# A change to a kernel

A Trainium2 kernel in raw Bass. Each change is traced through the code before it is run; then its result is given, and at the end why.

## The inputs

From the reference program:

~~~python
D_MODEL = 1024
BATCH = 1
SEQ = 512
DEPTH = 1
MEM_LEN = 256
RMS_EPS = 1e-6
RW_HEADS = 8
RW_HEAD_DIM = 64
RW_WIDTH = RW_HEADS * RW_HEAD_DIM
DECAY_LORA = 64
AAA_LORA = 64
LNX_EPS = 64e-5
L2_EPS = 1e-12
SW_HEADS = 8
SW_KV_HEADS = 2
SW_GROUP = SW_HEADS // SW_KV_HEADS
SW_HEAD_DIM = 64
SW_WIDTH = SW_HEADS * SW_HEAD_DIM
SW_KV_WIDTH = SW_KV_HEADS * SW_HEAD_DIM
WINDOW = 128
BLOCK = 128
ROPE_THETA = 10000.0
NEG_INF = -1e30
X_HEADS = 4
X_HEAD_DIM = 128
X_WIDTH = X_HEADS * X_HEAD_DIM
N_BRANCHES = 3
IN_SPLITS = (RW_WIDTH, RW_WIDTH, RW_WIDTH, DECAY_LORA, AAA_LORA, RW_WIDTH,
             SW_WIDTH, SW_KV_WIDTH, SW_KV_WIDTH, SW_WIDTH,
             X_WIDTH, X_WIDTH,
             N_BRANCHES * D_MODEL)
IN_WIDTH = sum(IN_SPLITS)
N_MEM = 256
A_HEADS = 8
HEAD_DIM = 64
A_WIDTH = A_HEADS * HEAD_DIM
IDX_HEADS = 4
IDX_DIM = 64
TOPK_MAX = 256
Q_BLOCK = 128
B_GROUPS = 8
B_WIDTH = D_MODEL - A_WIDTH
CONV_B_WIDTH = 31
MIX_WIDTH = A_WIDTH + B_WIDTH
D_FF = 2816
def setup_inputs(seed=0):
    out = dict(first_inputs(seed))
    for name, value in second_inputs(seed + 1).items():
        if name != "x":
            out[name + "_2"] = value
    return out
def setup_inputs(seed=0):
    import zlib
    import numpy as np
    out = dict(_drawn_inputs(seed))
    spreads = {}
    factors = {'mem_norm_g': 8.0,
     'w2': 3.443,
     'a0': 2.819,
     'k_k': 3.345,
     'lnx_g': 2.698,
     'lnx_b': 8.0,
     'q_norm_g': 8.0,
     'k_norm_g': 8.0,
     'sinks': 8.0,
     'xq_norm_g': 8.0,
     'xk_norm_g': 8.0,
     'norm_mix_g_2': 3.431,
     'conv_b_b_2': 3.574,
     'ln_b_g_2': 5.698,
     'ln_b_b_2': 7.142,
     'norm_cross_g_2': 8.0,
     'norm_mem_g_2': 8.0,
     'norm_ffn_g_2': 3.988,
     'ffn_conv_b_2': 6.032,
     'norm_final_g_2': 2.952}
    for name, (base, spread) in spreads.items():
        noise = np.random.default_rng([zlib.crc32(name.encode()), seed]).standard_normal(out[name].shape)
        drawn = base * np.exp(spread * noise) if base else spread * noise
        out[name] = __import__('jax').numpy.asarray(drawn.astype(out[name].dtype))
    for name, factor in factors.items():
        out[name] = (out[name] * factor).astype(out[name].dtype)
    return out
~~~

## The kernel

This version passes the check below. Parts that the changes do not touch are left out, as marked.

~~~python
import math
from contextlib import ExitStack
import numpy as np
import concourse.bass as bass
from concourse import mybir
P = 128
T = 512
NT = T // P
D = 1024
KD = D // P
M = 256
HD = 64
# ... lines 13 to 15 left out
TAPS, FTAPS = 31, 3
# ... lines 17 to 20 left out
MASKED = -1e30
# ... lines 22 to 43 left out
def constants():
# ... lines 45 to 49 left out
    row, col = i[:, None], i[None, :]
# ... lines 51 to 85 left out
    after = np.where(col > row, MASKED, 0.0)
# ... lines 87 to 92 left out
        self.sem, self.n = sem, 0
# ... lines 94 to 96 left out
def build(nc, xt, memt, mem2t, weights, cols_d, cst_d, wa2_d, pos_d, pos2_d, out_d):
# ... lines 98 to 102 left out
    ADD, SUB, MUL, MAX, MIN = ALU.add, ALU.subtract, ALU.mult, ALU.max, ALU.min
    with ExitStack() as ctx:
# ... lines 105 to 168 left out
        mem2 = take(KD, M)
        k2, v2 = take(KD, M), take(2, D)
        mix = take(8, T)
# ... lines 172 to 193 left out
        def col(name, i=0, n=1, of=cols):
            o, m = COLS[name]
            assert i + n <= m
            return of[:, o + i:o + i + n]
# ... lines 198 to 200 left out
        def tok(t, n=P):
            return slice(t * n, (t + 1) * n)
# ... lines 203 to 227 left out
        block1_done, glu_ready, glu_used, u_ready = (signal(n) for n in ("block1_done", "glu_ready", "glu_used", "u_ready"))
        rel_ready, rel_used = signal("rel_ready"), signal("rel_used")
        tap_ready, tap_added, squares_ready = signal("tap_ready"), signal("tap_added"), signal("conv_squares_ready")
        conv_ready, mix_ready, conv_th = signal("conv_ready"), signal("mix_ready"), signal("conv_th")
# ... lines 232 to 240 left out
        def stage(name, *kinds):
            start[name] = len(groups)
            groups.extend(kinds)
        A8, V8, V4 = ("act", KD), ("dve", KD), ("dve", 4)
        EARLY, LATE = (4, 5), (0, 1, 2, 3, 6, 7)
        stage("attention operands", *[A8] * (8 + 10 + 8))
        stage("recurrence operands", *[A8] * 17)
        stage("gates early", *[A8, V4, A8, V4] * len(EARLY))
        stage("gates late", *[A8, V4, A8, V4] * len(LATE))
        stage("gates a", *[A8] * 8)
        stage("proj a", *[V4] * 8)
# ... lines 252 to 259 stand in the diff
        stage("ffn", V8, V8, *[A8] * (2 * FF - 2))
        stage("down", *[("dve", FF)] * 8)
        def reads(who, g):
            return sum(w == who for w, _ in groups[:g + 1])
        def through(stage_, n):
            done = 0
            while done < len(stage_) and 2 * n >= sum(b for _, b in stage_[:done + 1]):
                done += 1
            return done
        def stage_groups(name, after):
# ... lines 270 to 276 stand in the diff
        NPANEL = nblocks // PB
        GLU, FRONT, OUT2_CONV, OUT2 = 696, 760, 952, 984
# ... lines 279 to 294 left out
        for g, (_, n) in enumerate(groups):
            nb += n
            while len(last_user) < nb // PB:
                last_user.append(g + 1)
        def window_jobs():
            jobs = []
            for b in range(NT):
                for pair in range(4):
                    kv = pair // 2
                    k0 = max(b - 1, 0) * P
                    nk = (b + 1) * P - k0
                    score = [[(memq[64 * u_:64 * u_ + 64, pair, tok(b)], skd[64 * u_:64 * u_ + 64, kv, k0:k0 + nk])]
                             for u_ in range(2)]
                    pv = [(lambda o, u_=u_: o[64 * u_:64 * u_ + 64, 0:P],
                           [(sv[:, k0 // P + s, kv * HD:kv * HD + HD], lambda pt, s=s, u_=u_: pt[:, (2 * s + u_) * P:(2 * s + u_ + 1) * P])
                            for s in range(nk // P)]) for u_ in range(2)]
                    mask = con("causal", 1) if b == 0 else con("band", 0, 2 * P)
                    jobs.append((nk, HD ** -0.5, score, mask, col("sinks", 2 * pair, 2), pv,
                                 lambda o: o[:, 0:P], yb[:, pair, tok(b)], yb[:, pair, tok(b)]))
            return jobs
        def memory_jobs():
            jobs = []
            for hd in range(4):
                for j in range(2):
                    score = [[(xq[:, hd, tok(2 * j + u_)], km[:, hd, :])] for u_ in range(2)]
                    pv = [(lambda o: o[:, 0:2 * P],
                           [(vm[:, s, tok(hd)], lambda pt, s=s: pt[:, 2 * s * P:2 * (s + 1) * P]) for s in range(2)])]
                    dst = yc[:, hd, tok(j, 2 * P)]
                    jobs.append((M, P ** -0.5, score, None, None, pv, lambda o: o[:, 0:2 * P], dst, dst))
            return jobs
        def sparse_jobs():
            jobs = []
            for b in range(NT):
                nk = (b + 1) * P
                mask = con("causal", 1) if b == 0 else sel[:, b - 1, 0:nk]
                for pair in range(4):
                    for us in ([0, 1],) if b < 2 else ([0], [1]):
                        score = [[(q2[64 * u_:64 * u_ + 64, pair, tok(b)], kd[64 * u_:64 * u_ + 64, 0:nk])] for u_ in us]
                        n = len(us)
                        pv = [(lambda o, u_=u_: o[64 * u_:64 * u_ + 64, 0:P],
                               [(vwi[:, s, 0:HD], lambda pt, s=s, i=i, n=n: pt[:, (n * s + i) * P:(n * s + i + 1) * P])
                                for s in range(nk // P)]) for i, u_ in enumerate(us)]
                        lo, hi = 64 * us[0], 64 * us[-1] + 64
                        jobs.append((nk, HD ** -0.5, score, mask, None, pv, lambda o, lo=lo, hi=hi: o[lo:hi, 0:P],
                                     mix[lo:hi, pair, tok(b)], None))
            return jobs
        def cross_jobs():
            jobs = []
            for hd in range(4):
                for j in range(2):
                    score = [[(qc[:, 2 * hd + c, tok(2 * j + u_)], k2[:, 2 * hd + c, :]) for c in range(2)] for u_ in range(2)]
                    pv = [(lambda o, c=c: o[:, 2 * c * P:2 * (c + 1) * P],
                           [(v2[:, s, tok(2 * hd + c)], lambda pt, s=s: pt[:, 2 * s * P:2 * (s + 1) * P]) for s in range(2)])
                          for c in range(2)]
                    jobs.append((M, (2 * P) ** -0.5, score, None, None, pv,
                                 lambda o: o[:, :].rearrange("p (c t) -> p c t", c=2),
# ... lines 351 to 358 stand in the diff
            mm = nc.tensor.matmul
            bufs = {"att": (SP, PT), "sq": kk, "lo": sq}
# ... lines 361 to 372 left out
            def dense_bank():
                g = state["group"]
                if g >= 2:
                    who = groups[g - 2][0]
                    pe.wait_ge((dense_act if who == "act" else dense_dve).sem, reads(who, g - 2))
# ... lines 378 to 381 left out
            def dense_pairs(srcs, n=T):
                o = dense_bank()
                for c, src in enumerate(srcs):
                    last = mm(o[:, 0:n], weight(), src, start=c == 0, stop=c == len(srcs) - 1)
                    if c == len(srcs) - 1:
                        end_group(last)
                    if c % 2:
                        yield
            def dense(src, kt=KD, n=T):
                for _ in dense_pairs([src[:, c, :] for c in range(kt)], n):
# ... lines 392 to 409 left out
            def stream(list_of_srcs):
                for srcs in list_of_srcs:
                    yield from dense_pairs(srcs)
            def fill(work, pairs=1):
                for _ in range(pairs):
                    next(work, None)
            def finish(work):
                for _ in work:
                    pass
            def dense_tokens_pairs(src, tiles, n=P):
                o = dense_bank()
                w = [weight() for _ in range(KD)]
                for t in range(tiles):
                    for c in range(KD):
                        last = mm(o[:, t * n:(t + 1) * n], src[:, c, tok(t)], w[c][:, 0:n], start=c == 0, stop=c == KD - 1)
                        if t == tiles - 1 and c == KD - 1:
                            end_group(last)
                        if c % 4 == 3:
                            yield
            def dense_tokens(src, tiles, n=P):
                for _ in dense_tokens_pairs(src, tiles, n):
# ... lines 431 to 442 left out
            def take_pair(kind):
                _, _, read = rings[kind]
# ... lines 445 to 461 left out
                single("a", con("ones"), slot(0))
            def single(kind, lhsT, rhs, n=T):
# ... lines 464 to 470 stand in the diff
                    if i < n:
                        nk, _, score, *_ = jobs[i]
                        o = take_bank("v")
                        for u_, parts in enumerate(score):
                            if u_ and parts[0][0].base_partition() != score[0][0][0].base_partition():
                                other_rows(last)
# ... lines 477 to 483 stand in the diff
                        att["p"] += 1
                        pe.wait_ge(p_ready.sem, att["p"])
                        o = take_bank("a")
                        pbuf = bufs["att"][0][:, (att["p"] - 1) % 4]
                        for s in range(nk // P):
                            for u_ in range(U):
# ... lines 490 to 496 stand in the diff
                        pe.wait_ge(pt_ready.sem, att["pt"])
                        o = take_bank("o")
                        pt = bufs["att"][1][:, (att["pt"] - 1) % 2]
                        for view, parts in pv:
# ... lines 501 to 509 stand in the diff
            norm_sums(con("ones"), 1, KD)
            pe.wait_ge(norm_applied.sem, 1)
            for n in range(4):
                dense(mem, n=M)
# ... lines 514 to 524 left out
            fill(work, 8)
            norm_sums(con("head_ones"), 1, 1)
            fill(work, 4)
# ... lines 528 to 530 left out
            fill(work, 4)
# ... lines 532 to 535 left out
            fill(work, 4)
            norm_sums(con("ones"), 4, 1)
            fill(work, 8)
            norm_sums(con("ones"), 4, 1, M)
# ... lines 540 to 543 left out
            attention(window_jobs() + memory_jobs(), work)
# ... lines 545 to 551 left out
            for i in range(4):
                single("a", wa2[0:64, tok(i)], lwa[0:64, :])
                single("a", wa2[64:128, tok(i)], lwa[64:128, :])
                fill(work, 6)
# ... lines 556 to 561 left out
            for t in range(NT):
                for hb in range(2):
                    it = 2 * t + hb
                    heads = [(4 * hb + j, (4 * hb + j) // 2, 64 * (j % 2)) for j in range(4)]
                    def gram(o, slot_, lhs, rhs):
                        done = []
                        for j, (hd, i, p0) in enumerate(heads):
                            at = (2 * slot_ + j // 2) * P
                            done.append(mm(o[:, j % 2, at:at + P], lhs[p0:p0 + 64, i, tok(t)], rhs[p0:p0 + 64, i, tok(t)],
                                           start=True, stop=True))
                        return done[2:]
                    def chunk_gram(o, slot_, lhs, rhs):
                        done = []
                        for j, (hd, i, p0) in enumerate(heads):
                            at = (2 * slot_ + j // 2) * C
                            for c in range(2):
                                cols_ = tok(2 * t + c, C)
# ... lines 579 to 636 left out
                    for j, (hd, i, p0) in enumerate(heads):
                        last = mm(o[p0:p0 + 64, (j // 2) * P:(j // 2 + 1) * P], WU[:, j, 0:HD], RB[:, tok(j)], start=True, stop=True)
                    v_done.inc(last)
                    o = take_bank("v")
                    for j, (hd, i, p0) in enumerate(heads):
                        ov = o[p0:p0 + 64, (j // 2) * P:(j // 2 + 1) * P]
                        mm(ov, WU[:, j, HD:P], RB[:, tok(j)], start=True, stop=False)
                        last = mm(ov, vT[:, tok(hd, HD)], RK[:, tok(j)], start=False, stop=True)
                    v_done.inc(last)
                    o = take_bank("v")
                    for c in range(2):
# ... lines 648 to 650 left out
                        for j, (hd, i, p0) in enumerate(heads):
                            q0 = (c * 2 + j // 2) * HD
                            last = mm(o[p0:p0 + 64, q0:q0 + HD], WU[cr, j, 0:HD], bT[cr, tok(hd, HD)], start=True, stop=True)
                    v_done.inc(last)
                    o = take_bank("v")
                    for c in range(2):
# ... lines 657 to 659 left out
                        for j, (hd, i, p0) in enumerate(heads):
                            q0 = (c * 2 + j // 2) * HD
                            mm(o[p0:p0 + 64, q0:q0 + HD], bT[cr, tok(hd, HD)], WU[cr, j, HD:P], start=True, stop=False)
                            last = mm(o[p0:p0 + 64, q0:q0 + HD], kT[cr, tok(hd, HD)], vT[cr, tok(hd, HD)], start=False, stop=True)
                    v_done.inc(last)
                    fill(work, 2)
                pe.wait_ge(mn_ready.sem, 2 * (t + 1))
                for c in range(2):
# ... lines 668 to 673 left out
                    for hd in range(8):
                        i, p0 = hd // 2, 64 * (hd % 2)
                        last = mm(o[p0:p0 + 64, i * C:(i + 1) * C], s[p0:p0 + 64, i * HD:(i + 1) * HD],
                                  r[p0:p0 + 64, i, tok(cc, C)], start=True, stop=True)
                    v_done.inc(last)
                    if cc < 7:
                        o = take_bank("v")
                        for hd in range(8):
                            i, p0 = hd // 2, 64 * (hd % 2)
# ... lines 683 to 690 left out
            fill(work, 4)
# ... lines 692 to 695 left out
            for j in range(8):
                if j == 0:
                    pe.wait_ge(norm_applied.sem, 2 + 5 + 8 + 4 + 4)
                for _ in dense_pairs([ya[:, c, :] for c in range(4)]):
                    pass
            bufs.update(att=(SP2, PT2), sq=sq_hi2)
            for j in range(8):
                if j == 0:
                    pe.wait_ge(merged_ready.sem, 8)
                if j == 2:
                    norm_sums(con("ones"), 1, KD, M)
# ... lines 707 to 709 left out
            dense_tokens(h, NT, 68)
            work = stream([hs] * 12)
# ... lines 712 to 748 stand in the diff
                end_group(last)
            def conv_variance():
                o = dense_bank()
                for i in range(4):
# ... lines 753 to 760 stand in the diff
            for j in range(8):
                o = dense_bank()
                for c in range(KD):
                    last = mm(o[:, :], weight(), mix[:, (c + 4) % KD, :], start=c == 0, stop=c == KD - 1)
# ... lines 765 to 768 left out
            pe.wait_ge(dense_dve.sem, reads("dve", start["cross o"] - 1))
            pe.wait_ge(dense_act.sem, reads("act", start["cross o"] - 1))
            attention(cross_jobs())
# ... lines 772 to 787 left out
        def _(act):
# ... lines 789 to 794 left out
            st = {"dense": 0, "a": 0, "norm": 0, "th": 0, "p": 0, "pt": 0, "gate": 0, "tap": 0, "product": 0}
            mine = [g for g, (w, _) in enumerate(groups) if w == "act"]
# ... lines 797 to 799 left out
            def dense_in():
                g = mine[st["dense"]]
                act.wait_ge(dense_done.sem, g + 1)
                st["dense"] += 1
                return bank[g % 2]
# ... lines 805 to 808 left out
            def norms(srcs, tiles, ln_scale, eps, out_bias="zero", n=T, scales=None, refined=False, after=None, preload=False):
                act.wait_ge(norm_applied.sem, st["norm"])
                if preload:
                    nc.scalar.preload_act_table_set("natural_log_exp_and_others")
                for i, s in enumerate(srcs):
                    if after is not None:
                        act.wait_ge(dense_dve.sem, after + i + 1)
                    do(fn(slot(i)[:, 0:n], s, ACT.Square, scale=1.0 if scales is None else scales[i]),
                       sq_ready if after is None else square_ready)
# ... lines 818 to 825 left out
                st["norm"] += cnt
            def silu_in(dst):
                o = dense_in()
# ... lines 829 to 838 left out
            def copy_dense(dst, src, **kw):
                do(fn(dst, src, ACT.Copy, **kw), dense_act)
            def raw_tile(n):
                o = dense_in()
# ... lines 843 to 846 left out
            def gate():
                o = dense_in()
# ... lines 849 to 853 left out
            def read_through(reading, stage_, pairs):
                while reading["done"] < through(stage_, pairs):
# ... lines 856 to 867 stand in the diff
                        act.wait_ge(bias_ready.sem, st["p"])
                        s = (st["p"] - 1) % 4
                        sbuf = bufs["att"][0][:, s]
                        raw_scores = sbuf
                        if mask is None:
                            act.wait_ge(v_done.sem, v0 + i + 1)
                            raw_scores = bank[2 + (v0 + i) % 2]
                        for u_ in range(len(score)):
                            if sinks is not None:
                                do(fn(small[:, s, 6 + u_:7 + u_], sinks[:, u_:u_ + 1], ACT.Exp, bias=small[:, s, 2 + u_:3 + u_], scale=1.0))
                            do(fn(sbuf[:, u_ * nk:(u_ + 1) * nk], raw_scores[:, u_ * nk:(u_ + 1) * nk], ACT.Exp,
                                  bias=small[:, s, 2 + u_:3 + u_], scale=scale, accum_out=small[:, s, 4 + u_:5 + u_]),
                               exp_done if u_ == len(score) - 1 else act_chain)
                    if i >= 2:
                        nk, _, score, *_ = jobs[i - 2]
                        o = a_in()
                        st["pt"] += 1
                        if st["pt"] > 2:
                            act.wait_ge(o_done.sem, st["pt"] - 2)
# ... lines 887 to 894 stand in the diff
                a_read.n += 1
            act.dma_start(cols[:, :], cols_d).then_inc(cols_in.sem, 16)
# ... lines 897 to 903 left out
            norms([mem[:, i, :] for i in range(KD)], KD, 1.0 / D, col("eps6"), n=M)
# ... lines 905 to 909 left out
            for n in range(4):
                copy_dense(km[:, n, :], dense_in()[:, 0:M])
            for n in range(4):
                copy_dense(vm[:, :, tok(n)], dense_in()[:, 0:M].rearrange("p (s d) -> p s d", s=2))
            for n in range(4):
                copy_dense(memq[:, n], dense_in()[:, :])
            copy_dense(skn, dense_in()[:, :])
            copy_dense(sv, dense_in()[:, :].rearrange("p (s d) -> p s d", s=NT))
            for n in range(4):
                copy_dense(xq[:, n], dense_in()[:, :])
# ... lines 920 to 929 left out
            norms([km[:, i, :] for i in range(4)], 1, 1.0 / P, col("eps6"), n=M, refined=True)
            silu_in(yc[:, 3])
            act.wait_ge(raw_used.sem, 1)
            attention(window_jobs() + memory_jobs(), RECUR,
# ... lines 934 to 938 left out
            reading = {"done": 0, "todo": [gate] * (2 * len(EARLY))}
            for i in range(4):
# ... lines 941 to 953 left out
                read_through(reading, GEARLY, 6 * i)
            read_through(reading, GEARLY, 24)
            act.wait_ge(head_done.sem, 4)
            reading = {"done": 0, "todo": [gate] * (2 * len(LATE))}
            act.wait_ge(o_read.sem, 24)
            for t in range(NT):
                for hb in range(2):
                    it = 2 * t + hb
                    read_through(reading, GLATE, 9 * it)
# ... lines 963 to 970 left out
                    for l in range(1, 6):
# ... lines 972 to 978 left out
                        read_through(reading, GLATE, 9 * it + l)
# ... lines 980 to 984 left out
                    read_through(reading, GLATE, 9 * it + 6)
            read_through(reading, GLATE, 6 * 12)
# ... lines 987 to 990 left out
            for j in range(8):
                do(fn(gates_a[:, j, :], dense_in()[:, :], ACT.Tanh, scale=0.5), dense_act)
            bufs.update(att=(SP2, PT2), sq=sq_hi2)
            act.wait_ge(merged_ready.sem, 8)
            act.wait_ge(mem2_in.sem, 16)
            norms([mem2[:, i, :] for i in range(KD)], KD, 1.0 / D, col("eps6"), n=M)
            act.wait_ge(trig_ready.sem, 2)
            do(fn(trig[:, :, :], trig[:, :, :], ACT.Sin), sin_ready)
            norms([x[:, i, :] for i in range(KD)], KD, 1.0 / D, col("eps6"), after=reads("dve", start["w_out"] - 1))
            copy_dense(kraw, dense_in()[:, :])
            copy_dense(vwi, dense_in()[:, 0:NT * 68].rearrange("p (t d) -> p t d", t=NT))
            def glu_gate(i):
                if i >= 2:
                    act.wait_ge(u_ready.sem, i - 1)
                do(fn(thg[:, i % 2], dense_in()[:, :], ACT.Tanh, scale=0.5), dense_act)
            def glu_value(i):
# ... lines 1007 to 1013 stand in the diff
                        act.wait_ge(u_ready.sem, i + 1)
                        do(fn(mix[:, 4 + i, :], u[:, i, 0:T], ACT.Identity, bias=col("conv_b", i), scale=weight_))
                    else:
                        k = st["product"]
                        if k >= 4:
                            act.wait_ge(tap_added.sem, k - 3)
                        do(fn(cprod[:, k % 4], u[:, i, w:w + T], ACT.Copy, scale=weight_), tap_ready)
                        st["product"] += 1
                    st["tap"] += 1
                    n -= 1
            def relus(t):
                nk = (2 + t) * P
                for hd in range(4):
                    n = 4 * t + hd
                    o = a_in()
                    if n >= 2:
                        act.wait_ge(rel_used.sem, n - 1)
# ... lines 1031 to 1054 stand in the diff
                do(fn(slot(0), o[:, :], ACT.Ln, bias=col("eps6"), scale=1.0 / 512), dense_act)
# ... lines 1056 to 1069 stand in the diff
            attention(cross_jobs())
            norms([x[:, i, :] for i in range(KD)], KD, 1.0 / D, col("eps6"), after=reads("dve", start["cross o"] - 1), preload=True)
            act.wait_ge(ffn_c.sem, 1)
            for f in range(FF + 1):
                if 1 <= f < FF:
                    o = dense_in()
# ... lines 1076 to 1082 left out
                if 1 <= f < FF:
                    if f >= 2:
                        act.wait_ge(ffn_prod.sem, f - 1)
                    copy_dense(upr[:, f % 2], dense_in()[:, :])
            norms([x[:, i, :] for i in range(KD)], KD, 1.0 / D, col("eps6"), after=reads("dve", start["down"] - 1), preload=True)
        @block.vector
        def _(dve):
# ... lines 1090 to 1095 left out
            st = {"dense": 0, "v": 0, "gate": 0, "o": 0, "rinv": 0, "square": 0, "used": 0, "tap": 0, "att": 0, "exp": 0}
            mine = [g for g, (w, _) in enumerate(groups) if w == "dve"]
# ... lines 1098 to 1105 left out
            def ts(out, a, s1, s2, o0, o1, sig=dve_chain):
                do(V.tensor_scalar(out, a, s1, s2, o0, o1), sig)
            def ts1(out, a, s1, o0, sig=dve_chain):
                do(V.tensor_scalar(out, a, s1, None, o0), sig)
            def stt(out, a, s, b, o0, o1, sig=dve_chain):
                do(V.scalar_tensor_tensor(out=out, in0=a, scalar=s, in1=b, op0=o0, op1=o1), sig)
# ... lines 1112 to 1117 left out
            def dense_in():
                g = mine[st["dense"]]
                dve.wait_ge(dense_done.sem, g + 1)
                st["dense"] += 1
                return bank[g % 2]
            def gated(j, more):
# ... lines 1124 to 1127 left out
                o = dense_in()
                stt(tmp[:, 2] if more else partial[j], gt[n % 2], 1.0, o[:, :], ADD, MUL, dense_dve)
# ... lines 1130 to 1132 left out
            def read_through(reading, stage_, pairs):
                while reading["done"] < through(stage_, pairs):
                    f = reading["todo"].pop(0)
                    if f is not None:
                        f()
                    reading["done"] += 1
# ... lines 1139 to 1149 left out
            def rinv_refined(i, n=T):
# ... lines 1151 to 1154 left out
                ts(t, t, -0.5, 1.5, MUL, ADD)
                tt(t, t, y, MUL)
                return t
            def angles(src, name, sig, which):
# ... lines 1159 to 1163 left out
                for c in range(2):
                    ts(tmp[:, 2], tmp[:, 1], 1 / (2 * math.pi), 0.25 * c, MUL, ADD)
                    ts(tmp[:, 2], tmp[:, 2], ROUND, ROUND, ADD, SUB)
                    a = tmp[:, 1]
                    for part in TWO_PI:
                        stt(tmp[:, 3], tmp[:, 2], -part, a, MUL, ADD)
# ... lines 1170 to 1172 left out
                    ts(trig[:, c], tmp[:, 3], math.pi - 4e-7, -math.pi + 4e-7, MIN, MAX, sig if c else dve_chain)
            def apply_norm(g, n=T, tiles=KD, src=x, dst=h):
                ri = rinv_in(0, n)
                for i in range(tiles):
                    stt(dst[:, i, :], src[:, i, :], col(g, i), ri, MUL, MUL, h_ready if dst is h else dve_chain)
                signal_now(norm_applied)
            def scaled_start(dst0, dst1):
                ri = rinv_in(0)
                tt(dst0, dense_in()[:, :], ri, MUL, dense_dve)
# ... lines 1182 to 1185 left out
                o = dense_in()
# ... lines 1187 to 1194 left out
            def rope_dup(dst):
                o = v_in()
                tt(tmp[:, 0], o[:, :], trig[:, 1], MUL, v_read)
# ... lines 1198 to 1209 stand in the diff
                        w = U * nk
                        o = v_in()
                        s = st["att"] % 4
# ... lines 1213 to 1223 left out
                        else:
                            stt(mx, mx, scale, sinks, MUL, MAX)
                            ts1(nb_, mx, -1.0, MUL, bias_ready)
                    if 1 <= i <= n:
                        nk, scale, score, mask, sinks, *_ = jobs[i - 1]
# ... lines 1229 to 1241 left out
                    if i >= 4:
                        _, _, _, _, _, _, view, dst, gate = jobs[i - 4]
# ... lines 1244 to 1250 left out
                    if i in after:
                        after[i]()
                read_through(reading, stage_, 4 * len(stage_))
# ... lines 1254 to 1259 left out
            apply_norm("mem_norm_g", M, KD, mem, mem)
# ... lines 1261 to 1263 left out
            for i in range(4):
                ri = rinv_refined(i)
                stt(memq[:, i, :], memq[:, i, :], col("q_g"), ri, MUL, MUL, norm_applied)
                signal_now(rope_in)
            ri = rinv_refined(0)
            stt(skn, skn, col("k_g"), ri, MUL, MUL, norm_applied)
# ... lines 1270 to 1275 left out
            for i in range(4):
                ri = rinv_refined(i)
                stt(xq[:, i, :], xq[:, i, :], col("xq_g"), ri, MUL, MUL, norm_applied)
            for i in range(4):
                ri = rinv_refined(i, M)
                stt(km[:, i, :], km[:, i, :], col("xk_g"), ri, MUL, MUL, norm_applied)
# ... lines 1282 to 1297 left out
            reading = {"done": 0, "todo": gated_todo(EARLY)}
# ... lines 1299 to 1325 left out
            reading = {"done": 0, "todo": gated_todo(LATE)}
# ... lines 1327 to 1349 left out
            for t in range(NT):
# ... lines 1351 to 1396 left out
                for c in range(2):
                    cc = 2 * t + c
                    src = NN[:, c]
                    if cc:
                        o = v_in()
                        ys = rwy[:, :, tok(cc, C)]
# ... lines 1403 to 1410 left out
            read_through(reading, GLATE, 6 * 12)
            signal_now(lnx_ready)
            for i in range(4):
                o = v_in()
                stt(rwy[:, i, :], o[:, :], -1.0 / HD, rwy[:, i, :], MUL, ADD, v_read)
                signal_now(lnx_ready)
            bufs["lo"] = gn_sq
            for i in range(4):
                ri = rinv_in(i)
                stt(tmp[:, 0], rwy[:, i, :], col("lnx_g", i), ri, MUL, MUL)
                stt(tmp[:, 0], tmp[:, 0], col("lnx_b", i), bonus[:, i, :], ADD, ADD)
                tt(ya[:, i, :], tmp[:, 0], ya[:, i, :], MUL, norm_applied)
            bufs["lo"] = sq
            for j in range(8):
                dve.wait_ge(dense_act.sem, reads("act", start["gates a"] + j))
                o = dense_in()
                stt(tmp[:, 0], gates_a[:, j, :], 1.0, o[:, :], ADD, MUL, dense_dve)
                tt(merged[:, j, :], tmp[:, 0], partial[j], ADD, merged_ready)
            def add_tile(j, s=1.0):
                o = dense_in()
                stt(x[:, j, :], o[:, :], s, x[:, j, :], MUL, ADD, dense_dve)
# ... lines 1432 to 1439 left out
            for s in range(4):
                do(V.memset(u[:, s, 0:TAPS - 1], 0.0), u_zero if s == 3 else dve_chain)
            bufs.update(att=(SP2, PT2), sq=sq_hi2)
            for j in range(KD):
# ... lines 1444 to 1447 left out
                if j == 3:
                    dve.wait_ge(mem2_in.sem, 16)
                    apply_norm("norm_mem_g", M, KD, mem2, mem2)
# ... lines 1451 to 1463 left out
            for t in range(SEL):
                nk = (2 + t) * P
                for hd in range(4):
                    n = 4 * t + hd
                    dve.wait_ge(rel_ready.sem, n + 1)
                    w = vwi[:, 1 + t, HD + hd:HD + hd + 1]
                    if hd == 0:
                        ts1(sc[:, t, 0:nk], rel[:, n % 2, 0:nk], w, MUL, rel_used)
                    else:
# ... lines 1473 to 1479 stand in the diff
                    rope_dup(kd)
                for t in range(SEL):
                    nk = (2 + t) * P
                    do(V.max(max8[:, t, :], sc[:, t, 0:nk]))
                    do(V.match_replace(sc[:, t, 0:nk], max8[:, t, :], sc[:, t, 0:nk], TAKEN))
# ... lines 1485 to 1500 stand in the diff
                    stt(mix[:, 4 + i, :], o[:, :], -1.0 / 512, mix[:, 4 + i, :], MUL, ADD, conv_ready)
                signal_now(dense_dve)
            def conv_scale():
                ri = rinv_in(0)
                for i in range(4):
                    tt(mix[:, 4 + i, :], mix[:, 4 + i, :], ri, MUL, conv_ready)
            def conv_gate():
                for i in range(4):
# ... lines 1509 to 1517 stand in the diff
            add_dense("norm_ffn_g")
            do(V.memset(gpad[:, :, 0:FTAPS - 1], 0.0), ffn_c)
            scaled_start(gpad[:, 0, FTAPS - 1:T + FTAPS - 1], upr[:, 0])
            for f in range(FF + 1):
                if f < FF:
# ... lines 1523 to 1525 left out
                    ts(cv[:, s], gpad[:, s, 0:T], col("ffn_w", f * FTAPS), col("ffn_b", f), MUL, ADD)
                    stt(cv[:, s], gpad[:, s, 1:T + 1], col("ffn_w", f * FTAPS + 1), cv[:, s], MUL, ADD)
                    stt(cv[:, s], gpad[:, s, 2:T + 2], col("ffn_w", f * FTAPS + 2), cv[:, s], MUL, ADD, ffn_c)
                if f >= 1:
                    s = (f - 1) % 2
                    dve.wait_ge(ffn_th.sem, f)
                    stt(tmp[:, 0], thf[:, s], 1.0, cv[:, s], ADD, MUL)
# ... lines 1533 to 1539 left out
        def _(pool):
# ... lines 1541 to 1562 left out
            pool.dma_start(mem2, mem2t).then_inc(mem2_in.sem, 16)
            pool.wait_ge(u_zero.sem, 1)
            def glu(i):
                pool.wait_ge(glu_ready.sem, i + 1)
# ... lines 1567 to 1581 stand in the diff
                do(G.tensor_tensor(h[:, i, :], h[:, i, :], sq[:, 0, :], MUL), x_final_pool)
        @block.sync
        def _(sp):
# ... lines 1585 to 1598 left out
def kernel(**inputs):
    import concourse.bacc as bacc
    from concourse.bass_utils import run_bass_kernel_spmd
# ... lines 1602 to 1609 left out
    q, kp, vp, qip, kip, wip, glu = np.split(w_in2, np.cumsum([512, 64, 64, 256, 64, 4]), axis=1)
    pad = np.zeros((D, 60), np.float32)
    w_in2 = blocks(np.concatenate([q, kp, kip, qip, vp, wip, pad], 1))
    ga, gg = blocks(glu[:, :512]), blocks(glu[:, 512:])
# ... lines 1614 to 1624 left out
    w_out2 = blocks(a["w_out_2"][0])
# ... lines 1626 to 1651 left out
    put("conv_w", a["conv_b_w_2"][0].T.reshape(4, P, TAPS).transpose(1, 0, 2).reshape(P, -1))
    put("conv_b", per_feature(a["conv_b_b_2"][0]))
# ... lines 1654 to 1674 left out
~~~

## The check

Each version is built for the chip and then run in the instruction-level simulator with its race detector on. The run must end, and the outputs must be finite and agree with the reference within bounds. A version can fail by a data race, a semaphore race, a deadlock, NaN or inf, wrong values, a read of memory that it has not written, or a refusal by the build. The simulator fills memory that was never written with NaN and refuses most reads of bytes that still belong to an earlier tile.

## Change 1, to the kernel above

~~~diff
--- before.py
+++ after.py
@@ -252,8 +252,7 @@
         stage("w_out", *[V8] * 8)
         stage("index", V8, V8, A8, A8)
         stage("front", *[A8] * 12)
-        stage("cross kv", *[A8] * 16)
-        stage("conv norm", ("dve", 0), ("act", 0))
+        stage("cross kv", *[A8] * 12, ("dve", 0), A8, A8, ("act", 0), A8, A8)
         stage("w_out_2", *[V8] * 8)
         stage("cross q", V8, V8, *[A8] * 6)
         stage("cross o", *[V8] * 8)
@@ -270,7 +269,7 @@
             return groups[start[name]:start[after]]
         RECUR = stage_groups("recurrence operands", "gates early")
         GEARLY = stage_groups("gates early", "gates late")
-        CROSSKV = stage_groups("cross kv", "conv norm")
+        CROSSKV = stage_groups("cross kv", "w_out_2")
         GLATE = stage_groups("gates late", "gates a")
         nblocks = sum(n for _, n in groups)
         assert nblocks == weights.shape[0] * PB, (nblocks, weights.shape)
@@ -351,8 +350,14 @@
                                  oc[:, 2 * hd:2 * hd + 2, tok(j, 2 * P)], None))
             return jobs
         v_before = []
-        DVE_TILES = 1
-        POOL_TAPS = (TAPS - 1) * (4 - DVE_TILES)
+        SPLIT = 14
+        POOL_TAPS = TAPS - 1 + SPLIT - 1
+        def even_fills(i):
+            return 1, 1, 1
+        def sparse_fills(i):
+            return (1, 1, 1) if i < 13 else (1, 0, 1)
+        def issued(fills, i):
+            return sum(sum(fills(k)) for k in range(i + 1))
         block = ctx.enter_context(nc.Block())
         @block.tensor
         def _(pe):
@@ -464,7 +469,7 @@
                 o = take_bank(kind)
                 rings[kind][1].inc(mm(o[:, 0:n], lhsT, rhs, start=True, stop=True))
             att = {"p": 0, "pt": 0}
-            def attention(jobs, work=iter(()), fills=(1, 1, 1), after={}):
+            def attention(jobs, work=iter(()), fills=even_fills):
                 n = len(jobs)
                 v_before.append(state["v"])
                 for i in range(n + 3):
@@ -477,7 +482,7 @@
                             for c, (a, b) in enumerate(parts):
                                 last = mm(o[:, u_ * nk:(u_ + 1) * nk], a, b, start=c == 0, stop=c == len(parts) - 1)
                         v_done.inc(last)
-                    fill(work, fills[0])
+                    fill(work, fills(i)[0])
                     if 2 <= i <= n + 1:
                         nk, _, score, *_ = jobs[i - 2]
                         U = len(score)
@@ -490,7 +495,7 @@
                                 last = nc.tensor.transpose(o[:, (U * s + u_) * P:(U * s + u_ + 1) * P],
                                                            pbuf[:, u_ * nk + s * P:u_ * nk + (s + 1) * P], con("ident"))
                         a_done.inc(last)
-                    fill(work, fills[1])
+                    fill(work, fills(i)[1])
                     if i >= 3:
                         pv = jobs[i - 3][5]
                         att["pt"] += 1
@@ -501,9 +506,7 @@
                             for s, (vs, ps) in enumerate(parts):
                                 last = mm(view(o), vs, ps(pt), start=s == 0, stop=s == len(parts) - 1)
                         o_done.inc(last)
-                    fill(work, fills[2])
-                    if i in after:
-                        after[i]()
+                    fill(work, fills(i)[2])
             pe.wait_ge(ones_in.sem, 16)
             hs = [h[:, c, :] for c in range(KD)]
             norm_sums(con("ones"), 1, KD, M)
@@ -712,37 +715,32 @@
             pe.wait_ge(dense_dve.sem, reads("dve", start["index"] + 1))
             for i in range(2):
                 single("v", con("rot2"), qi[:, i, :])
-                fill(work, 2)
+            fill(work, 2)
             pe.wait_ge(dense_act.sem, reads("act", start["index"] + 2))
             single("v", con("dup1"), kraw)
             single("v", con("rot2dup1"), kraw)
-            fill(work, 4)
+            fill(work, 2)
             pe.wait_ge(rope_done.sem, 6 + 3)
             for t in range(SEL):
                 nk = (2 + t) * P
                 for hd in range(4):
                     p0 = 64 * (hd % 2)
                     single("a", qi[p0:p0 + 64, hd // 2, tok(1 + t)], kid[p0:p0 + 64, 0:nk], nk)
-                    fill(work)
-            fill(work, 12)
+                    fill(work, hd % 2)
+            fill(work, 22)
             pe.wait_ge(dense_act.sem, reads("act", start["front"] + 7))
             for i in range(4):
                 single("v", con("rot2"), q2[:, i, :])
-                fill(work, 2)
+                fill(work)
             single("v", con("dup0"), kraw)
-            fill(work, 2)
+            fill(work)
             single("v", con("rot2dup0"), kraw)
             finish(work)
             pe.wait_ge(rope_done.sem, 6 + 8)
             pe.wait_ge(norm_applied.sem, NA + 1)
-            def cross_kv():
-                for n in range(8):
-                    yield from dense_pairs([mem2[:, c, :] for c in range(KD)], M)
-                for n in range(8):
-                    yield from dense_tokens_pairs(mem2, 2)
             def conv_mean():
                 pe.wait_ge(tap_added.sem, POOL_TAPS)
-                pe.wait_ge(conv_ready.sem, DVE_TILES)
+                pe.wait_ge(conv_ready.sem, 3)
                 o = dense_bank()
                 for i in range(4):
                     last = mm(o[:, :], con("ones"), mix[:, 4 + i, :], start=i == 0, stop=i == 3)
@@ -753,8 +751,17 @@
                     pe.wait_ge(squares_ready.sem, i + 1)
                     last = mm(o[:, :], con("ones"), slot(i), start=i == 0, stop=i == 3)
                 end_group(last)
+            def cross_kv():
+                for n in range(8):
+                    yield from dense_pairs([mem2[:, c, :] for c in range(KD)], M)
+                for n in range(8):
+                    yield from dense_tokens_pairs(mem2, 2)
+                    if n == 3:
+                        conv_mean()
+                    if n == 5:
+                        conv_variance()
             work = cross_kv()
-            attention(sparse_jobs(), work, (1, 1, 2), {18: conv_mean, 21: conv_variance})
+            attention(sparse_jobs(), work, sparse_fills)
             finish(work)
             pe.wait_ge(mix_ready.sem, 4)
             pe.wait_ge(o_read.sem, state["o"])
@@ -856,12 +863,14 @@
                     if stage_[reading["done"]][0] == "act":
                         reading["todo"].pop(0)()
                     reading["done"] += 1
-            def attention(jobs, stage_=(), todo=(), rate=3, after={}):
+            def attention(jobs, stage_=(), todo=(), fills=even_fills, before={}):
                 n = len(jobs)
                 v0 = v_before.pop(0)
                 reading = {"done": 0, "todo": list(todo)}
                 for i in range(n + 2):
-                    read_through(reading, stage_, rate * (i - 1))
+                    if i in before:
+                        before[i]()
+                    read_through(reading, stage_, issued(fills, i - 2))
                     if i < n:
                         nk, scale, score, mask, sinks, *_ = jobs[i]
                         st["p"] += 1
@@ -887,8 +896,6 @@
                         w = len(score) * nk
                         do(fn(bufs["att"][1][:, (st["pt"] - 1) % 2, 0:w], o[:, 0:w], ACT.Copy), pt_ready)
                         a_read_inc()
-                    if i in after:
-                        after[i]()
                 read_through(reading, stage_, 4 * len(stage_))
             def a_read_inc():
                 act.sem_inc(a_read.sem, 1)
@@ -1007,7 +1014,7 @@
                 do(fn(ga[:, i % 2], dense_in()[:, :], ACT.Copy), glu_ready)
                 dense_act_inc()
             def taps(n):
-                while n and st["tap"] < TAPS * (4 - DVE_TILES):
+                while n and st["tap"] < TAPS + SPLIT:
                     i, w = divmod(st["tap"], TAPS)
                     weight_ = col("conv_w", i * TAPS + w)
                     if w == 0:
@@ -1031,24 +1038,25 @@
                     do(fn(rel[:, n % 2, 0:nk], o[:, 0:nk], ACT.Relu, scale=HD ** -0.5), rel_ready)
                     a_read_inc()
             glu_gate(0)
+            relus(0)
+            relus(1)
             glu_value(0)
-            relus(0)
+            relus(2)
             glu_gate(1)
-            relus(1)
+            taps(5)
             glu_value(1)
-            taps(4)
-            relus(2)
+            taps(5)
             for i in range(4):
                 copy_dense(q2[:, i], dense_in()[:, :])
-                taps(4)
+                taps(5)
             for i in range(2, 4):
                 glu_gate(i)
-                taps(4)
+                taps(5)
                 glu_value(i)
-                taps(4)
+                taps(5)
             def conv_squares():
                 for i in range(4):
-                    act.wait_ge(conv_ready.sem, DVE_TILES + i + 1)
+                    act.wait_ge(conv_ready.sem, 3 + i + 1)
                     do(fn(slot(i), mix[:, 4 + i, :], ACT.Square), squares_ready)
             def conv_rinv():
                 o = dense_in()
@@ -1056,14 +1064,14 @@
                 do(fn(slot(0), slot(0), ACT.Exp, bias=col("zero"), scale=-0.5), rinv_ready)
             def conv_tanh():
                 for i in range(4):
-                    act.wait_ge(conv_ready.sem, DVE_TILES + 4 + i + 1)
+                    act.wait_ge(conv_ready.sem, 3 + 4 + i + 1)
                     do(fn(tmp[:, i], mix[:, 4 + i, :], ACT.Tanh, bias=col("ln_b_b", i, of=half), scale=col("ln_b_g", i, of=half)), conv_th)
-            after = {i: (lambda: taps(4)) for i in range(18)}
-            after.update({20: conv_squares, 22: conv_rinv, 24: conv_tanh})
             attention(sparse_jobs(), CROSSKV,
                       [lambda n=n: copy_dense(k2[:, n, :], dense_in()[:, 0:M]) for n in range(8)] +
-                      [lambda n=n: copy_dense(v2[:, :, tok(n)], dense_in()[:, 0:M].rearrange("p (s d) -> p s d", s=2)) for n in range(8)],
-                      4, after)
+                      [lambda n=n: copy_dense(v2[:, :, tok(n)], dense_in()[:, 0:M].rearrange("p (s d) -> p s d", s=2)) for n in range(6)] +
+                      [conv_rinv] +
+                      [lambda n=n: copy_dense(v2[:, :, tok(n)], dense_in()[:, 0:M].rearrange("p (s d) -> p s d", s=2)) for n in range(6, 8)],
+                      sparse_fills, {20: conv_squares, 25: conv_tanh})
             norms([x[:, i, :] for i in range(KD)], KD, 1.0 / D, col("eps6"), after=reads("dve", start["w_out_2"] - 1), preload=True)
             for j in range(2, 8):
                 copy_dense(qc[:, j], dense_in()[:, :])
@@ -1198,12 +1206,11 @@
                 o = v_in()
                 tt(tmp[:, 1], o[:, :], trig[:, 0], MUL, v_read)
                 tt(dst, tmp[:, 0], tmp[:, 1], ADD, rope_done)
-            def attention(jobs, stage_=(), todo=(), rate=3, after={}):
+            def attention(jobs, stage_=(), todo=(), fills=even_fills, after={}):
                 n = len(jobs)
                 reading = {"done": 0, "todo": list(todo)}
                 for i in range(n + 4):
-                    if i >= 1:
-                        read_through(reading, stage_, rate * (i - 1))
+                    read_through(reading, stage_, issued(fills, i - 2))
                     if i < n:
                         nk, scale, score, mask, sinks, *_ = jobs[i]
                         U = len(score)
@@ -1473,7 +1480,7 @@
                         stt(sc[:, t, 0:nk], rel[:, n % 2, 0:nk], w, sc[:, t, 0:nk], MUL, ADD, rel_used)
                 tt(sc[:, t, nk - P:nk], sc[:, t, nk - P:nk], con("causal", 1), ADD)
             for rnd in range(TOPK // 8):
-                if rnd == 6:
+                if rnd == 11:
                     dve.wait_ge(dense_act.sem, reads("act", start["front"] + 7))
                     for i in range(4):
                         rope(q2[:, i, :], q2[:, i, :])
@@ -1485,16 +1492,19 @@
             for t in range(SEL):
                 nk = (2 + t) * P
                 ts(sel[:, t, 0:nk], sc[:, t, 0:nk], -3e38, MASKED, ALU.is_gt, MUL)
+            rest = [(1, w) for w in range(SPLIT, TAPS)] + [(i, w) for i in range(2, 4) for w in range(TAPS)]
             def conv_taps(n):
-                for w in range(st["tap"], min(st["tap"] + n, TAPS)):
-                    acc = mix[:, 7, :]
+                for i, w in rest[st["tap"]:st["tap"] + n]:
+                    acc = mix[:, 4 + i, :]
+                    if w == SPLIT and i == 1:
+                        dve.wait_ge(tap_added.sem, POOL_TAPS)
                     if w == 0:
-                        dve.wait_ge(u_ready.sem, 4)
-                        ts(acc, u[:, 3, 0:T], col("conv_w", 3 * TAPS), col("conv_b", 3), MUL, ADD)
+                        dve.wait_ge(u_ready.sem, i + 1)
+                        ts(acc, u[:, i, 0:T], col("conv_w", i * TAPS), col("conv_b", i), MUL, ADD)
                     else:
-                        stt(acc, u[:, 3, w:w + T], col("conv_w", 3 * TAPS + w), acc, MUL, ADD,
+                        stt(acc, u[:, i, w:w + T], col("conv_w", i * TAPS + w), acc, MUL, ADD,
                             conv_ready if w == TAPS - 1 else dve_chain)
-                    st["tap"] += 1
+                st["tap"] += n
             def conv_centre():
                 o = dense_in()
                 for i in range(4):
@@ -1509,9 +1519,9 @@
                     dve.wait_ge(conv_th.sem, i + 1)
                     ts(mix[:, 4 + i, :], mix[:, 4 + i, :], col("ln_b_g", i, of=half), col("ln_b_b", i, of=half), MUL, ADD)
                     stt(mix[:, 4 + i, :], tmp[:, i], 1.0, mix[:, 4 + i, :], ADD, MUL, mix_ready)
-            after = {i: (lambda: conv_taps(2 * DVE_TILES)) for i in range(16)}
-            after.update({19: conv_centre, 23: conv_scale, 25: conv_gate})
-            attention(sparse_jobs(), CROSSKV, [None] * 16, 4, after)
+            after = {i: (lambda: conv_taps(5)) for i in range(16)}
+            after.update({23: conv_scale, 26: conv_gate})
+            attention(sparse_jobs(), CROSSKV, [None] * 12 + [conv_centre] + [None] * 5, sparse_fills, after)
             add_dense("norm_cross_g")
             scaled_start(qc[:, 0], qc[:, 1])
             attention(cross_jobs())
@@ -1567,15 +1577,15 @@
                 do(G.tensor_scalar(thg[:, i % 2], thg[:, i % 2], 0.5, 0.5, MUL, ADD))
                 do(G.tensor_tensor(u[:, i, TAPS - 1:TAPS - 1 + T], thg[:, i % 2], ga[:, i % 2], MUL), u_ready)
             glu(0)
-            glu(1)
             for k in range(POOL_TAPS):
-                if k == 24:
+                if k == 4:
+                    glu(1)
+                if k == 33:
                     glu(2)
-                if k == 31:
-                    glu(3)
                 pool.wait_ge(tap_ready.sem, k + 1)
                 acc = mix[:, 4 + k // (TAPS - 1), :]
                 do(G.tensor_tensor(acc, acc, cprod[:, k % 4], ADD), tap_added)
+            glu(3)
             pool.wait_ge(h_ready.sem, h_ready.n)
             pool.wait_ge(rinv_ready.sem, rinv_ready.n)
             for i in range(5, KD):
~~~

### Trace

1. Hunks in order.
 - Stages: "conv norm" is removed and its two zero-weight groups move inside "cross kv", after group 12 and after two more; CROSSKV now ends at "w_out_2".
 - Constants: SPLIT = 14, POOL_TAPS = 30 + 13 = 43, and the new `even_fills`, `sparse_fills` and `issued`.
 - PE attention: `fills` becomes a function of i and `after` goes.
 - PE front: fill counts move around the "v" and "a" singles.
 - PE: `conv_mean` and `conv_variance` move into the `cross_kv` generator.
 - ACT attention: `before` replaces `after`, and reads follow `issued(fills, i - 2)`.
 - ACT front: relus, glu and taps are reordered; taps stop at 45; conv waits use 3; `conv_rinv` becomes a todo entry.
 - DVE: attention reads as on ACT; rope at rnd 11; `conv_taps` covers the rest of tile 1 and tiles 2 and 3; `conv_centre` becomes a todo entry.
 - Pool: glu(1) at k 4, glu(2) at k 33, glu(3) after the loop.

2. Tap counts. ACT taps 0 to 44 are tile 0 (w 0..30) and tile 1 (w 0..13), giving 30 + 13 = 43 products, equal to POOL_TAPS. Pool's `4 + k // 30` picks tile 4 for k 0..29 and tile 5 for 30..42. The calls offer 10 × 5 = 50 taps, enough. DVE `rest` is 17 + 62 = 79, and 16 × 5 = 80 covers it. `conv_ready` rises once each for i = 1, 2, 3, so 3 is the right base. Counts agree.

3. Does mix[:, 5] pass from Pool to DVE in order? `if w == SPLIT and i == 1: dve.wait_ge(tap_added.sem, POOL_TAPS)` precedes the first DVE access, and tile 0 is final by then as well. Tiles 2 and 3 wait `u_ready` 3 and 4. Closed.

4. Can Pool's glu placement block ACT? ACT issues products 0..3 before glu_value(1), and Pool meets glu(1) at k = 4. Product 4 needs tap_added 1. The next taps give products 4..8, and the q2 trips give 9..28. After glu_gate(2), taps 30..34 give products 29..32, and Pool meets glu(2) at k = 33, with glu_value(2) next on ACT. Product 37 needs tap_added 34, which follows glu(2). glu_value(3) comes before the last taps call, and glu(3) ends the Pool loop. No cycle.

5. Front fills on PE: 2 + 2 + 6 + 22 = 32 pairs, that is 8 groups of 4, before the `front + 7` wait, as with the old 4 + 4 + 12 + 12. Group 1 finishes at pair 8 (t = 1, hd = 3), and ACT reads it after relus(1). Group 2 opens at pair 9 and needs group 0, which ACT reads first of all. Closed. The TOPK line is left out. Block 0 uses only the causal mask while block 1 (256 keys) is selected, which suggests a TOPK of at least 128 and so 16 or more rounds; rnd 11 then occurs.

6. Group kinds in "cross kv". PE order is 12 dense, mean, 2 dense, variance, 2 dense. The stage has 12 act, dve, 2 act, act, 2 act. ACT todo has 8 + 6 + 1 + 2 = 17 entries for 17 act groups. DVE todo has 18 entries for 18 groups, with centre at index 12. Order agrees.

7. Timing of the stage. Jobs number 4 + 4 + 8 + 8 = 24. `sparse_fills` gives 3 pairs for i = 0..12 (39) and 2 after, so issued(13) = 41, issued(15) = 45, issued(16) = 47, issued(17) = 49. `dense_pairs` yields at c = 1, 3, 5, 7 and `dense_tokens_pairs` at c = 3, 7 of two tiles, so each makes four yields. Local group g therefore opens on fill 4g + 1 for g up to 11, and needs g - 2 read.

8. Early trips. g = 2 opens on fill 9, PE i = 2, third slot. ACT reads group 0 at i = 3, since issued(1) = 6 is at least 4 and issued(0) = 3 is not. ACT trip 2 needs only scores and transposes that PE issues earlier in trip 2. g = 3 opens on fill 13, i = 4, first slot, and ACT reads group 1 at i = 4 (issued(2) = 9). g = 5 opens on fill 21, i = 6, third slot, after the transposes that ACT trip 6 needs. g = 11 opens on fill 45, PE i = 15, third slot; group 9 needs 40 pairs, and issued(13) = 41 lets ACT read it at i = 15. No block so far.

9. The inserted group. Fill 48 is the first slot of PE i = 17 and ends local group 11 (v2 n = 3). The middle fill is 0. Fill 49 is the third slot. It resumes after the last yield of n = 3, runs `conv_mean()` with no yield, and goes straight into `dense_tokens_pairs` for n = 4. One fill thus opens two groups, local 12 and local 13.

10. Does local 12 get through? It waits for group 10: 44 pairs, and issued(15) = 45, so ACT reads it at the start of i = 17, reachable. `conv_ready` 3 comes after DVE trip 15, also reachable.

11. Does local 13 get through? `dense_bank` runs `pe.wait_ge((dense_act ...).sem, reads(who, g - 2))`, with g - 2 being local group 11, an act group. For ACT, `through` needs 2n >= 96, so n >= 48. At ACT i = 18 the bound is issued(16) = 47, so group 11 is not read. It is read only at the start of i = 19, where issued(17) = 49.

12. Can ACT reach i = 19? Trip 18 is below 24, so ACT runs `act.wait_ge(bias_ready.sem, st["p"])` for job 18. DVE produces that in its trip 18, after `o = v_in()`, which needs the scores of job 18. PE issues those at the top of trip 18, while it stands in the last fill of trip 17. The `before` entries are at 20 and 25, so no earlier read of group 11 exists. The cycle is PE on dense_act, ACT on bias_ready, DVE on v_done, PE.

13. Could reordering break the cycle? The Trainium skill's PSUM page says the ScalarE and VectorE queues are strict FIFO, and its TensorE page says matmuls start in program order with only weight loads pulled ahead. The score matmul of job 18 cannot pass the blocked wait, so the cycle does not depend on timing.

14. Weighing: tap counts, buffer hand-overs, group kinds and Pool placement all close. The one fault is certain on every schedule: at fill 49 the mean takes a dense bank, the next group needs group 11 read one trip sooner, and ACT's lagged schedule cannot supply it. No earlier race or bad read was found. The forecast is a deadlock in the sparse attention at PE trip 17.

Verdict before the run: it deadlocks (chance of passing: 4 in 100).

### Result

The version deadlocked.

~~~text
DeadlockException: Deadlock detected!
simulate(): machine quiescent with 10 timeline(s) still parked — deadlock:
  Core 0: ACT waits for DVE, DVE waits for PE, PE waits for ACT.
  Core 0: ACT is stuck at I-7278 (Activation, kernel.py:887): bias_ready (Sem146) is 42 and must be >= 43. DVE I-10553 (TensorScalarPtr, kernel.py:1117) would add 1, but comes 2 instructions after I-10549, where DVE is stuck; 13 more instructions would add to it.
  Core 0: DVE is stuck at I-10549 (TensorTensor, kernel.py:1113): vbank_done (Sem119) is 201 and must be >= 202. PE I-4330 (Matmult, kernel.py:483) would add 1, but comes 5 instructions after I-4324, where PE is stuck; 13 more instructions would add to it.
  Core 0: PE is stuck at I-4324 (EventSemaphore, just before kernel.py:429): dense_read_by_act (Sem117) is 92 and must be >= 93. ACT I-7286 (Activation, kernel.py:847) would add 1, but comes 4 instructions after I-7278, where ACT is stuck; 53 more instructions would add to it.
  Core 0: PL is stuck at I-11705 (EventSemaphore, just before kernel.py:1592): h_ready (Sem186) is 24 and must be >= 64. DVE I-10697 (TensorScalarPtr, kernel.py:1117) would add 1, but comes 88 ins
~~~

## Trying a fix

Steps 11 and 12 found it: dense_read_by_act 92 of 93 is group 11's missing read, bias_ready 42 of 43 and vbank_done 201 of 202 are job 18. Variance repeats it at fill 57. ACT must read one trip sooner, in this attention only.

~~~diff
--- before.py
+++ after.py
@@ -864,5 +864,5 @@
                         reading["todo"].pop(0)()
                     reading["done"] += 1
-            def attention(jobs, stage_=(), todo=(), fills=even_fills, before={}):
+            def attention(jobs, stage_=(), todo=(), fills=even_fills, before={}, lag=2):
                 n = len(jobs)
                 v0 = v_before.pop(0)
@@ -871,5 +871,5 @@
                     if i in before:
                         before[i]()
-                    read_through(reading, stage_, issued(fills, i - 2))
+                    read_through(reading, stage_, issued(fills, i - lag))
                     if i < n:
                         nk, scale, score, mask, sinks, *_ = jobs[i]
@@ -1072,5 +1072,5 @@
                       [conv_rinv] +
                       [lambda n=n: copy_dense(v2[:, :, tok(n)], dense_in()[:, 0:M].rearrange("p (s d) -> p s d", s=2)) for n in range(6, 8)],
-                      sparse_fills, {20: conv_squares, 25: conv_tanh})
+                      sparse_fills, {20: conv_squares, 25: conv_tanh}, 1)
             norms([x[:, i, :] for i in range(KD)], KD, 1.0 / D, col("eps6"), after=reads("dve", start["w_out_2"] - 1), preload=True)
             for j in range(2, 8):
~~~

ACT now reads group 11 at trip 18 (issued(17) = 49) and group 14 at trip 22 (issued(21) = 57), before it needs scores that PE has still to issue. Each earlier read waits only for fills of the previous PE trip, which need older ACT and DVE work. Squares at 20 precede the variance. The risk is a fault in the convolution or a left-out wait that the deadlock hid. Chance of passing: 79 in 100.

The patched version passed the check.

The run confirms that the earlier ACT reads let the sparse attention end; the patched version was not run on a chip. It cures the fault. "ACT must read one trip sooner" is too strong: yields after the mean and variance, with the fill schedule counting them, are another place to mend. The place of the next group still has to be checked: with a single yield after the mean and the printed fill counts, group 13 would open in the first slot of PE trip 18, ahead of the transposes that ACT's trip 18 needs before ACT can reach trip 19, and the deadlock would stay. The patch gives up one trip of ACT's slack behind PE there, and no part of the change.

## Why change 1 failed

The rule comes from the code: with two banks in turn, `dense_bank` needs the read of the group two before. A group that takes a bank without fills of its own shortens the distance in fills: group 13 opens one fill after group 11 ends, where a group with four fills between them would make it five. ACT's lag has to fit the shorter distance. Before the change, `conv_mean` and `conv_variance` ran from `after` at trips 18 and 21. Four fills a trip had used up all 64 of the generator by trip 15, so no dense group opened behind either in the same fill. The Trainium skill's strict FIFO for ScalarE and VectorE, and in-order matmuls, leave no escape, so a chip would hang (not run).

The trace in hindsight. The forecast was right. Steps 9, 11 and 12 decided it, and the message shows the same three waits. Step 5 rested on a left-out `TOPK` line and a guess of at least 16 rounds. The run settles what matters there: PE passed the wait on `rope_done` and reached trip 17 of the sparse attention, so the rope at `rnd == 11` ran. It also shows that the Pool and tap order of step 4 does not block before that point, and the passing run of the patched version shows that it does not block later either.

To carry over. When extra work that takes a bank is inserted into a generator consumed in counted fills, check that the fill schedule counts it: find which fill opens the next group, and on which trip the other engine may read the group two before it.
